# A change to a kernel

A Trainium2 kernel in Tile. Each change is traced through the code before it is run; then its result is given, and at the end why.

## The inputs

From the reference program:

~~~python
D_MODEL = 2048
BATCH = 1
SEQ = 256
DEPTH = 2
N_MIXERS = 2
N_SSD_LAYERS = (DEPTH + 1) // 2
N_DSA_LAYERS = DEPTH // 2
DN_ALPHA = (2.0 * DEPTH) ** 0.25
DN_BETA = (8.0 * DEPTH) ** -0.25
LN_EPS = 1e-5
RMS_EPS = 1e-6
SSD_EXPAND = 2
SSD_D_INNER = SSD_EXPAND * D_MODEL
SSD_HEAD_DIM = 64
SSD_N_HEADS = SSD_D_INNER // SSD_HEAD_DIM
SSD_N_GROUPS = 8
SSD_HEADS_PER_GROUP = SSD_N_HEADS // SSD_N_GROUPS
SSD_D_STATE = 128
SSD_D_CONV = 4
SSD_CHUNK = 256
SSD_CONV_DIM = SSD_D_INNER + 2 * SSD_N_GROUPS * SSD_D_STATE
SSD_IN_DIM = SSD_D_INNER + SSD_CONV_DIM + SSD_N_HEADS
SSD_NORM_GROUP = SSD_D_INNER // SSD_N_GROUPS
DSA_N_HEADS = 32
DSA_HEAD_DIM = 128
DSA_WIDTH = DSA_N_HEADS * DSA_HEAD_DIM
DSA_Q_RANK = 512
DSA_KV_RANK = 256
IDX_N_HEADS = 16
IDX_HEAD_DIM = 64
IDX_TOPK = 256
Q_BLOCK = 128
DSA_IN_DIM = DSA_Q_RANK + DSA_KV_RANK + IDX_HEAD_DIM + IDX_N_HEADS + DSA_WIDTH
kernel_name = 'hybrid_ssd_dsa_deepnorm'
~~~

The reference program's inputs, by name, type and shape:

~~~text
x: float32 [1, 256, 2048]
ssd_w_in: float32 [1, 2048, 10304]
ssd_conv_w: float32 [1, 4, 6144]
ssd_conv_b: float32 [1, 6144]
ssd_dt_bias: float32 [1, 64]
ssd_a_log: float32 [1, 64]
ssd_d_skip: float32 [1, 64]
ssd_norm_g: float32 [1, 4096]
ssd_w_out: float32 [1, 4096, 2048]
dsa_w_in: float32 [1, 2048, 4944]
dsa_q_norm_g: float32 [1, 512]
dsa_kv_norm_g: float32 [1, 256]
dsa_w_uq: float32 [1, 512, 4096]
dsa_w_uk: float32 [1, 32, 256, 128]
dsa_w_uv: float32 [1, 32, 256, 128]
dsa_w_idx_q: float32 [1, 512, 1024]
dsa_w_out: float32 [1, 4096, 2048]
ln_g: float32 [2, 2048]
ln_b: float32 [2, 2048]
~~~

## The kernel

This version passes the check below. Parts that the changes do not touch are left out, as marked.

~~~python
import math
from contextlib import ExitStack
import concourse.bass as bass
import concourse.tile as tile
from concourse import mybir
from concourse.masks import make_identity
from concourse._compat import with_exitstack
F32 = mybir.dt.float32
F32R = mybir.dt.float32r
I32 = mybir.dt.int32
AF = mybir.ActivationFunctionType
ALU = mybir.AluOpType
PSUM = bass.MemoryType.PSUM
P = 128
T = 256
D = 2048
KT = D // P
NG = 8
NH1 = 64
NH2 = 32
NIX = 16
ALPHA = 4.0 ** 0.25
LN_EPS = 1e-5
RMS_EPS = 1e-6
ATT_SCALE = 128.0 ** -0.5
BIG = 1.5e38
GONE = -3.4e38
MAGIC = 1597463007.0
# ... lines 29 to 32 left out
PC_CONV = 0
PC_NORM = 240
PC_SKIP = 272
PC_LNG = 304
PC_LNB = 320
PC_QG = 336
PC_KVG = 340
PC_N = 342
RAW = 3
SPLIT = 4
EARLY = 4
class Unit:
    def __init__(self, src, width, pe):
        self.src, self.width, self.pe = src, width, pe
class Stream:
    def __init__(self, nc, wraw, whi, wlo):
        self.nc, self.wraw, self.whi, self.wlo = nc, wraw, whi, wlo
        self.units, self.starts, self.active = [], {}, []
        self.raws, self.parts = {}, {}
        self.pos = self.ready = 0
        self.limit = 1 << 30
    def add(self, src, width, pe):
        self.units.append(Unit(src, width, pe))
        return len(self.units) - 1
    def side(self, i, gen):
        self.starts.setdefault(i, []).append(gen)
    def load(self, i):
        if i < len(self.units):
            u = self.units[i]
            r = self.wraw.tile([P, 1024], F32, tag="raw", name=f"raw{i}")
            self.nc.sync.dma_start(r[:, :u.width], u.src)
            self.raws[i] = r
    def convert(self, i, eng):
        if i < len(self.units):
            w = self.units[i].width
            r = self.raws.pop(i)
            h = self.whi.tile([P, 1024], F32R, tag="hi", name=f"hi{i}")
            l = self.wlo.tile([P, 1024], F32R, tag="lo", name=f"lo{i}")
            self.nc.scalar.activation(h[:, :w], r[:, :w], AF.Copy)
            eng.tensor_sub(l[:, :w], r[:, :w], h[:, :w].bitcast(F32))
            self.parts[i] = (h, l)
        self.load(i + RAW)
    def convert_to(self, end, eng=None):
        while self.ready < min(end, self.limit):
            self.convert(self.ready, eng or self.nc.vector)
            self.ready += 1
    def run(self, end):
        while self.pos < end:
            i = self.pos
            self.convert_to(i + SPLIT)
            self.units[i].pe(*self.parts.pop(i))
            self.active += [fn(*a) for fn, *a in self.starts.pop(i, [])]
            self.active = [g for g in self.active if next(g, self) is not self]
            self.pos += 1
    def drain(self):
        for g in self.active:
            for _ in g:
                pass
        self.active = []
@with_exitstack
def trunk_kernel(ctx: ExitStack, tc: tile.TileContext, x, xt, w1, wdt, dtp, prm, wo1,
# ... lines 94 to 96 left out
    cpool = ctx.enter_context(tc.tile_pool(name="cpool", bufs=1))
    big = ctx.enter_context(tc.tile_pool(name="big", bufs=1))
    wraw = ctx.enter_context(tc.tile_pool(name="wraw", bufs=RAW))
    whi = ctx.enter_context(tc.tile_pool(name="whi", bufs=SPLIT))
    wlo = ctx.enter_context(tc.tile_pool(name="wlo", bufs=SPLIT))
    dram = ctx.enter_context(tc.tile_pool(name="dram", bufs=1, space=bass.MemoryType.DRAM))
    p_acc = ctx.enter_context(tc.tile_pool(name="p_acc", bufs=3, space=PSUM))
    p_y = ctx.enter_context(tc.tile_pool(name="p_y", bufs=2, space=PSUM))
    p_m = ctx.enter_context(tc.tile_pool(name="p_m", bufs=2, space=PSUM))
    p_s = ctx.enter_context(tc.tile_pool(name="p_s", bufs=1, space=PSUM))
    st = Stream(nc, wraw, whi, wlo)
    v = nc.vector
    def acc_tile(name):
        return p_acc.tile([P, 512], F32, tag="acc", name=name)
    def y_tile(name):
        return p_y.tile([P, 512], F32, tag="y", name=name)
    def m_tile(name):
        return p_m.tile([P, 512], F32, tag="m", name=name)
    def s_tile(name):
        return p_s.tile([P, 512], F32, tag="s", name=name)
    xT = big.tile([P, KT, 2 * T], F32R, tag="A", name="xT")
    scr = big.tile([P, 8192], F32, tag="C", name="scr")
    xr = scr[:, 0:4096].rearrange("p (k t) -> p k t", k=KT)
    w_dt = scr[:, 4096:5120].rearrange("p (k c) -> p k c", k=KT)
    par = cpool.tile([P, PC_N], F32, tag="par", name="par")
    dtb = cpool.tile([NH1, 2], F32, tag="dtb", name="dtb")
    nc.sync.dma_start(xr[:, 0:2, :], xt[:, 0:2, :])
    nc.gpsimd.dma_start(w_dt, wdt)
    nc.sync.dma_start(xr[:, 2:6, :], xt[:, 2:6, :])
    nc.gpsimd.dma_start(xr[:, 6:11, :], xt[:, 6:11, :])
    nc.sync.dma_start(xr[:, 11:16, :], xt[:, 11:16, :])
    nc.gpsimd.dma_start(dtb, dtp)
    nc.gpsimd.dma_start(par, prm)
    ident = cpool.tile([P, P], F32, tag="ident", name="ident")
    make_identity(nc, ident)
    cmask = cpool.tile([P, 384], F32, tag="cmask", name="cmask")
    nc.gpsimd.memset(cmask, 1.0)
    for a, w in ((0, 256), (256, 128)):
        nc.gpsimd.affine_select(out=cmask[:, a:a + w], in_=cmask[:, a:a + w], pattern=[[1, w]],
                                compare_op=ALU.is_ge, fill=0.0, base=0, channel_multiplier=-1)
    sel = cpool.tile([P, 2, 64], F32, tag="sel", name="sel")
    nc.gpsimd.memset(sel, 0.0)
    rowsel = cpool.tile([P, 2, P], F32, tag="rowsel", name="rowsel")
    nc.gpsimd.memset(rowsel, 1.0)
    rstdz = [cpool.tile([P, T], F32, tag=f"rstdz{k}", name=f"rstdz{k}") for k in range(2)]
    for k in range(2):
        nc.gpsimd.memset(sel[:, k, k:k + 1], 1.0 / 512.0)
        nc.gpsimd.affine_select(out=rowsel[:, k, :], in_=rowsel[:, k, :], pattern=[[0, P]],
                                compare_op=ALU.is_equal, fill=0.0, base=-k, channel_multiplier=1)
        nc.gpsimd.memset(rstdz[k], 0.0)
    convh = cpool.tile([P, 240], F32, tag="convh", name="convh")
    yg = [big.tile([P, KT, 2 * T], F32R, tag="B", name="yg0"), None]
    def rsqrt(pool, dst, val, n, w, tag):
        t = pool.tile([n, w], F32, tag=tag, name=tag)
        v.tensor_scalar(t.bitcast(I32), val.bitcast(I32), 1, None, op0=ALU.logical_shift_right)
        v.tensor_scalar(dst.bitcast(I32), t.bitcast(I32), -1, MAGIC, op0=ALU.mult, op1=ALU.add)
        for k in range(3):
            v.tensor_mul(t, dst, dst)
            v.scalar_tensor_tensor(t, t, -0.5, val, op0=ALU.mult, op1=ALU.mult)
            v.scalar_tensor_tensor(dst, t, 1.5, dst, op0=ALU.add, op1=ALU.mult)
            yield
    def rsqrt1(dst, val, t):
        v.tensor_scalar(t.bitcast(I32), val.bitcast(I32), 1, None, op0=ALU.logical_shift_right)
        v.tensor_scalar(dst.bitcast(I32), t.bitcast(I32), -1, MAGIC1, op0=ALU.mult, op1=ALU.add)
        for a in (A0, A1, A2):
            v.tensor_scalar(t, dst, dst, val, op0=ALU.mult, op1=ALU.mult)
            v.scalar_tensor_tensor(dst, t, -3.0 * a * a, dst, op0=ALU.add, op1=ALU.mult)
    def now(gen):
        for _ in gen:
            pass
    ssd = ExitStack()
    sp1 = ssd.enter_context(tc.tile_pool(name="sp1", bufs=1))
    sp2 = ssd.enter_context(tc.tile_pool(name="sp2", bufs=2))
    sp3 = ssd.enter_context(tc.tile_pool(name="sp3", bufs=3))
    acs_d = dram.tile([NH1, T], F32, tag="acs_d", name="acs_d")
    dtk = sp1.tile([P, 2, NH1], F32, tag="dtk", name="dtk")
    ask = sp1.tile([P, 2, NH1], F32, tag="ask", name="ask")
    p_dt = y_tile("p_dt")
    def small(k, n=T):
        return scr[0:NH1, 5120 + T * k:5120 + T * k + n]
    def dt_steps():
        x0, e, s, z, q, dtT, acs = (small(k) for k in range(7))
        an = small(7, 1)
        nc.scalar.activation(x0, p_dt[0:NH1, 0:T], AF.Identity, bias=dtb[:, 0:1])
        nc.scalar.activation(an, dtb[:, 1:2], AF.Exp)
        v.scalar_tensor_tensor(e, x0, -1.0, x0, op0=ALU.mult, op1=ALU.min)
        v.tensor_scalar_mul(an, an, -1.0)
        nc.scalar.activation(e, e, AF.Exp)
        v.tensor_scalar_add(s, e, 2.0)
        v.reciprocal(z, s)
# ... lines 187 to 191 left out
        for c in (15, 13, 11, 9, 7, 5, 3):
            v.scalar_tensor_tensor(q, q, 1.0 / c, z, op0=ALU.add, op1=ALU.mult)
            if c in (11, 5):
                yield
        yield
        v.scalar_tensor_tensor(q, q, 1.0, s, op0=ALU.add, op1=ALU.mult)
        v.tensor_scalar_max(x0, x0, 0.0)
        v.scalar_tensor_tensor(dtT, q, 2.0, x0, op0=ALU.mult, op1=ALU.add)
        v.tensor_scalar_mul(x0, dtT, an)
        v.tensor_tensor_scan(acs, x0, x0, 0.0, ALU.add, ALU.bypass)
        nc.gpsimd.dma_start(acs_d, acs)
        yield
        yield
        pt = m_tile("p_dtt")
        for k, src in enumerate((dtT, acs)):
            for h in range(2):
                o = k * 128 + h * 64
                nc.tensor.transpose(pt[:, o:o + 64], src[:, h * P:(h + 1) * P],
                                    ident[0:NH1, 0:NH1])
        yield
        v.tensor_copy(dtk.rearrange("p a b -> p (a b)"), pt[:, 0:128])
        v.tensor_copy(ask.rearrange("p a b -> p (a b)"), pt[:, 128:256])
        yield
        yg[1] = big.tile([P, KT, 2 * T], F32R, tag="C", name="yg1")
        yield
    def stream_w(half, cell, name):
        def pe(h, l):
            if half == 0:
                cell["ps"] = acc_tile(name)
            ps, src = cell["ps"][:, 0:T], cell["x"][0]
            for k in range(8):
                kt = half * 8 + k
                hk, lk = h[:, k * P:(k + 1) * P], l[:, k * P:(k + 1) * P]
                xh, xl = src[:, kt, 0:T], src[:, kt, T:2 * T]
                nc.tensor.matmul(ps, hk, xh, start=(kt == 0), stop=False)
                nc.tensor.matmul(ps, hk, xl, start=False, stop=False)
                nc.tensor.matmul(ps, lk, xh, start=False, stop=(kt == 15))
        return pe
    G = [dict() for _ in range(NG)]
    MS = {}
    def conv_steps(g, kind, ci, cc, cell):
        ps = cell["ps"]
        acc = sp3.tile([P, T], F32, tag="cacc", name=f"ca{cc}")
        rw = sp3.tile([P, T], F32, tag="craw", name=f"cr{cc}")
        def w(k):
            return convh[:, cc * 5 + k:cc * 5 + k + 1]
        nc.scalar.activation(acc, ps[:, 0:T], AF.Identity, scale=w(3), bias=w(4))
        nc.scalar.activation(rw, ps[:, 0:T], AF.Copy)
        yield
        for k in (2, 1, 0):
            d = 3 - k
            v.scalar_tensor_tensor(acc[:, d:], rw[:, :T - d], w(k), acc[:, d:],
                                   op0=ALU.mult, op1=ALU.add)
        yield
        nc.scalar.activation(rw, acc, AF.Tanh)
        yield
        if kind == "x":
            dst = sp2.tile([P, T], F32, tag="xs", name=f"xs{g}_{ci}", bufs=13)
        else:
            dst = sp1.tile([P, T], F32, tag=kind, name=f"{kind}{g}")
        v.scalar_tensor_tensor(dst, rw, 1.0, acc, op0=ALU.add, op1=ALU.mult)
        G[g][(kind, ci)] = dst
        yield
    def z_steps(g, ci, cell):
        ps = cell["ps"]
        th = sp3.tile([P, T], F32, tag="craw", name=f"zt{g}_{ci}")
        nc.scalar.activation(th, ps[:, 0:T], AF.Tanh, scale=0.5)
        yield
        zs = sp2.tile([P, T], F32, tag="zs", name=f"zs{g}_{ci}", bufs=4)
        v.scalar_tensor_tensor(zs, th, 1.0, ps[:, 0:T], op0=ALU.add, op1=ALU.mult)
        G[g][("z", ci)] = zs
        yield
    def cb_steps(g):
        pm = m_tile(f"cb{g}")
        b, c = G[g][("B", 0)], G[g][("C", 0)]
        nc.tensor.matmul(pm[:, 0:256], b[:, 0:P], c, start=True, stop=True)
        nc.tensor.matmul(pm[:, 256:384], b[:, P:T], c[:, P:T], start=True, stop=True)
        yield
        cm = sp2.tile([P, 384], F32, tag="cbm", name=f"cbm{g}")
        v.tensor_mul(cm, pm[:, 0:384], cmask)
        G[g]["cbm"] = cm
        yield
    def abc_steps(g, c):
        h = g * 8 + 2 * c
        a = sp3.tile([P, 2, T], F32, tag="abc", name=f"abc{h}")
        nc.gpsimd.dma_start(a, acs_d[h:h + 2, :].rearrange("(o h) t -> o h t", o=1)
                            .broadcast_to([P, 2, T]))
        G[g][("abc", c)] = a
        yield
    def m_steps(g, c):
        a = G[g].pop(("abc", c))
        es = []
        for k in range(2):
            hh = g * 8 + 2 * c + k
            e = sp3.tile([P, 384], F32, tag="E", name=f"E{hh}")
            v.tensor_scalar(e[:, 0:256], a[:, k, :], ask[:, 0, hh:hh + 1], 0.0,
                            op0=ALU.subtract, op1=ALU.min)
            v.tensor_scalar(e[:, 256:384], a[:, k, P:T], ask[:, 1, hh:hh + 1], 0.0,
                            op0=ALU.subtract, op1=ALU.min)
            es.append(e)
        yield
        for e in es:
            nc.scalar.activation(e, e, AF.Exp)
        yield
        ms = []
        for k, e in enumerate(es):
            hh = g * 8 + 2 * c + k
            m = sp2.tile([P, 384], F32, tag="M", name=f"M{hh}", bufs=4)
            cm = G[g]["cbm"]
            for s, a, b in ((0, 0, 256), (1, 256, 384)):
                v.scalar_tensor_tensor(m[:, a:b], e[:, a:b], dtk[:, s, hh:hh + 1], cm[:, a:b],
                                       op0=ALU.mult, op1=ALU.mult)
            ms.append(m)
        G[g][("M", c)] = ms
        yield
    def xst_steps(g, half):
        xsT = sp3.tile([P, 2, 2, P], F32, tag="xsT", name=f"xsT{g}_{half}")
        pm = m_tile(f"pxs{g}_{half}")
        for c in (0, 1):
            for s in (0, 1):
                o = (2 * c + s) * P
                nc.tensor.transpose(pm[:, o:o + P],
                                    G[g][("x", 2 * half + c)][:, s * P:(s + 1) * P], ident)
        yield
        nc.scalar.activation(xsT.rearrange("p c s k -> p (c s k)"), pm, AF.Copy)
        G[g][("xsT", half)] = xsT
        yield
    def y_steps(g, c):
        ms = G[g].pop(("M", c))
        py = y_tile(f"y{g}_{c}")
        xsT = G[g][("xsT", c // 2)]
        for s in (0, 1):
            ws = slice(s * 256, 256 + s * 128)
            for k in (0, 1):
                ks = slice(64 * k, 64 * k + 64)
                nc.tensor.matmul(py[ks, s * P:T], xsT[:, c % 2, s, ks], ms[k][:, ws],
                                 start=(s == 0), stop=(s == 1), skip_group_check=True)
        yield
        vt = G[g][("x", c)]
        j = PC_SKIP + g * 4 + c
        v.scalar_tensor_tensor(vt, vt, par[:, j:j + 1], py[:, 0:T], op0=ALU.mult, op1=ALU.add)
        v.tensor_mul(vt, vt, G[g].pop(("z", c)))
        yield
        sq = sp1.tile([P, T], F32, tag="sq", name=f"sq{g}_{c}")
        nc.scalar.activation(sq, vt, AF.Square)
        yield
        yield
        b, k = divmod(g, 2)
        if k == 0 and c == 0:
            MS[b] = s_tile(f"ms{b}")
        nc.tensor.matmul(MS[b][0:64, 0:T], sel[:, k, :], sq,
                         start=(k == 0 and c == 0), stop=(k == 1 and c == 3))
        yield
    def norm_steps(b):
        rs = rstdz[b % 2]
        ms = sp1.tile([2, T], F32, tag="msv", name=f"msv{b}")
        v.tensor_scalar_add(ms, MS[b][0:2, 0:T], 4.0 * RMS_EPS)
        yield from rsqrt(sp1, rs[0:2, :], ms, 2, T, "rq")
        yield
        yield
        pr = m_tile(f"rb{b}")
        for k in (0, 1):
            nc.tensor.matmul(pr[:, k * T:(k + 1) * T], rowsel[:, k, :], rs, start=True, stop=True)
        yield
        rb = sp1.tile([P, 512], F32, tag="rb", name=f"rbs{b}")
        nc.scalar.activation(rb, pr, AF.Copy)
        yield
        fts = {}
        for c in range(10):
            if c > 1:
                cc = 8 * b + c - 2
                dst = yg[cc // 16][:, cc % 16, :]
                v.tensor_sub(dst[:, T:2 * T], fts.pop(c - 2), dst[:, 0:T].bitcast(F32))
            if 0 < c < 9:
                cc = 8 * b + c - 1
                nc.scalar.activation(yg[cc // 16][:, cc % 16, 0:T], fts[c - 1], AF.Copy)
            if c < 8:
                g, cc = 2 * b + c // 4, 8 * b + c
                ft = fts[c] = sp3.tile([P, T], F32, tag="yf", name=f"yf{cc}")
                v.scalar_tensor_tensor(ft, G[g].pop(("x", c % 4)),
                                       par[:, PC_NORM + cc:PC_NORM + cc + 1],
                                       rb[:, (c // 4) * T:(c // 4 + 1) * T],
                                       op0=ALU.mult, op1=ALU.mult)
            yield
    xcell = [xT]
    for g in range(NG):
        for kind, n in (("B", 1), ("C", 1), ("x", 4), ("z", 4)):
            for ci in range(n):
                cell = {"x": xcell}
                for half in range(2):
                    k = len(st.units)
                    i = st.add(w1[k], 1024, stream_w(half, cell, f"acc{k}"))
                if kind == "z":
                    st.side(i, (z_steps, g, ci, cell))
                else:
                    cc = {"x": g * 4 + ci, "B": 32 + g, "C": 40 + g}[kind]
                    st.side(i, (conv_steps, g, kind, ci, cc, cell))
    n_ssd = len(st.units)
    def out_proj(arr, act, name, evac, lead, tail):
        cells = [{} for _ in range(4)]
        def mm(n, kb, h, l, half):
            ps = cells[n]["ps"][half]
            for k in range(2):
                kk = kb * 2 + k
                a = act[kk // 16][:, kk % 16, :]
                ah = a[:, half * P:(half + 1) * P]
                al = a[:, T + half * P:T + (half + 1) * P]
                hs, ls = h[:, k * 512:(k + 1) * 512], l[:, k * 512:(k + 1) * 512]
                nc.tensor.matmul(ps, ah, hs, start=(kk == 0), stop=False)
                nc.tensor.matmul(ps, ah, ls, start=False, stop=False)
                nc.tensor.matmul(ps, al, hs, start=False, stop=(kk == 31))
        held = []
        def unit(n, kb):
            def pe(h, l):
                if kb == 0:
                    mk = (acc_tile, y_tile)[n % 2]
                    cells[n]["ps"] = [mk(f"{name}{n}_{j}") for j in range(2)]
                mm(n, kb, h, l, 0)
                if n == 3 and kb >= 12:
                    held.append((n, kb, h, l))
                    if kb == 15:
                        tail(cells[n], held, mm)
                else:
                    mm(n, kb, h, l, 1)
            i = st.add(arr[n * 16 + kb], 1024, pe)
            if kb == 15 and n < 3:
                for half in range(2):
# ... lines 419 to 428 left out
    L = {}
    def residual(n, half, cell):
        cs = slice(n * 512, (n + 1) * 512)
        rr = L["r"][:, half, cs]
        v.scalar_tensor_tensor(rr, L["x"][:, half, cs], ALPHA, cell["ps"][half],
                               op0=ALU.mult, op1=ALU.add)
        v.bn_stats(L["st"][:, half, n, :], rr)
        yield
# ... lines 437 to 440 left out
    for g in range(NG):
        u = 20 * g
        gap = 5 if g < 7 else 2
        st.side(u + 9, (cb_steps, g))
        st.side(u + 13, (xst_steps, g, 0))
# ... lines 446 to 454 left out
    for a, b in ((0, 2), (2, 6), (6, 11), (11, 16)):
        nc.scalar.activation(xT[:, a:b, 0:T], xr[:, a:b, :], AF.Copy)
        v.tensor_sub(xT[:, a:b, T:2 * T], xr[:, a:b, :], xT[:, a:b, 0:T].bitcast(F32))
    for kt in range(KT):
        nc.tensor.matmul(p_dt[0:NH1, 0:T], w_dt[:, kt, :], xr[:, kt, :],
                         start=(kt == 0), stop=(kt == KT - 1))
    v.tensor_scalar_mul(convh, par[:, PC_CONV:PC_CONV + 240], 0.5)
    st.run(n_ssd + 27)
    ssd.close()
    d1 = ctx.enter_context(tc.tile_pool(name="d1", bufs=1))
    d2 = ctx.enter_context(tc.tile_pool(name="d2", bufs=2))
    rx = big.tile([P, 4, D], F32, tag="A", name="rx")
    L["r"], L["x"] = rx[:, 0:2, :], rx[:, 2:4, :]
    L["st"] = d1.tile([P, 2, 4, 6], F32, tag="st", name="st1")
    for n in range(2):
        cs = slice(n * 1024, (n + 1) * 1024)
        nc.gpsimd.dma_start(L["x"][:, :, cs], x[:, cs].rearrange("(h p) c -> p h c", p=P))
    x1_d = dram.tile([P, 2, D], F32, tag="x1_d", name="x1_d")
    def ln_stats(half):
        mv, rs, ve, t = (d1.tile([P, k], F32, tag=f"{t}{half}", name=f"{t}{half}")
                         for t, k in (("mv", 2), ("rs", 1), ("ve", 1), ("t", 1)))
        v.bn_aggr(mv, L["st"][:, half].rearrange("p a b -> p (a b)"))
        v.tensor_scalar_add(ve, mv[:, 1:2], LN_EPS)
        rsqrt1(rs, ve, t)
        return mv, rs
    X1 = []
    def stream_tok(kb, width, cell, name, held=None):
        def mm(kb, h, l, half):
            ps = cell["ps"][half][:, 0:width]
            for k in range(2):
                kt = kb * 2 + k
                ah = X1[0][:, kt, half * P:(half + 1) * P]
                al = X1[0][:, kt, T + half * P:T + (half + 1) * P]
                hs, ls = h[:, k * width:(k + 1) * width], l[:, k * width:(k + 1) * width]
                nc.tensor.matmul(ps, ah, hs, start=(kt == 0), stop=False)
                nc.tensor.matmul(ps, ah, ls, start=False, stop=False)
                nc.tensor.matmul(ps, al, hs, start=False, stop=(kt == 15))
        def pe(h, l):
            if kb == 0:
                cell["ps"] = [acc_tile(f"{name}{j}") for j in range(2)]
            mm(kb, h, l, 0)
            if held is None:
                mm(kb, h, l, 1)
                return
            held.append((kb, h, l))
            if len(held) == EARLY:
                L["second_half"](0)
                for a in held:
                    mm(*a, 1)
                L["second_half"](1)
        return pe
    GT = {}
    def gate_steps(h, cell):
        ps = cell["ps"]
        th = d2.tile([P, T], F32, tag="og", name=f"gth{h}", bufs=3)
        nc.scalar.activation(th, ps[:, 0:T], AF.Tanh, scale=0.5)
        yield
        g = d2.tile([P, T], F32, tag="gate", name=f"gate{h}", bufs=12)
        v.scalar_tensor_tensor(g, th, 1.0, ps[:, 0:T], op0=ALU.add, op1=ALU.mult)
        GT[h] = g
        yield
    def add_gate(h):
        cell = {"x": xcell}
        for half in range(2):
            i = st.add(wg[h * 2 + half], 1024, stream_w(half, cell, f"g{h}"))
        st.side(i, (gate_steps, h, cell))
    A = {}
    def lat_norm(cell, width, g0, nt, name, dst):
        bs = d1.tile([P, 2, 6], F32, tag=name + "b", name=name + "b")
        mv = d1.tile([P, 2, 2], F32, tag=name + "m", name=name + "m")
        ss = d1.tile([P, 2], F32, tag=name + "s", name=name + "s")
        rs = d1.tile([P, 2], F32, tag=name + "r", name=name + "r")
        ps, tok, dst = cell["ps"], A[name], A[dst]
        for half in range(2):
            nc.scalar.activation(tok[:, half, :], ps[half][:, 0:tok.shape[2]], AF.Copy)
            v.bn_stats(bs[:, half], ps[half][:, 0:width])
        yield
        for half in range(2):
            v.bn_aggr(mv[:, half, :], bs[:, half])
        v.tensor_mul(ss, mv[:, :, 0], mv[:, :, 0])
        v.scalar_tensor_tensor(ss, ss, RMS_EPS, mv[:, :, 1], op0=ALU.add, op1=ALU.add)
        now(rsqrt(d1, rs, ss, P, 2, "sq"))
        for half in range(2):
            v.tensor_scalar_mul(tok[:, half, 0:width], tok[:, half, 0:width], rs[:, half:half + 1])
        yield
        yield
        for q in range(nt // 2):
            pm = m_tile(f"{name}t{q}")
            for k in range(2):
                for half in range(2):
                    o = k * T + half * P
                    c = (2 * q + k) * P
                    nc.tensor.transpose(pm[:, o:o + P], tok[:, half, c:c + P], ident)
            yield
            for k in range(2):
                kt = 2 * q + k
                gs = par[:, g0 + kt:g0 + kt + 1]
                hi, lo = dst[:, kt, 0:T], dst[:, kt, T:2 * T]
                nc.scalar.activation(hi, pm[:, k * T:(k + 1) * T], AF.Copy, scale=gs)
                v.scalar_tensor_tensor(lo, pm[:, k * T:(k + 1) * T], gs, hi.bitcast(F32),
                                       op0=ALU.mult, op1=ALU.subtract)
            yield
    def kidx_steps(cell):
# ... lines 558 to 563 left out
        yield
        pm = m_tile("kdt")
        for half in range(2):
            nc.tensor.transpose(pm[:, half * P:(half + 1) * P], kd[:, half, :], ident)
        yield
        for k in range(2):
            ks = slice(64 * k, 64 * k + 64)
            v.tensor_copy(A["kp"][ks, k, :], pm[ks, 0:T])
        yield
    cells = {"kv": {}, "q": {}}
    held = []
    for kb in range(8):
        i = st.add(wcq[kb], 1024, stream_tok(kb, 512, cells["q"], "qp",
                                             held if kb < EARLY else None))
    st.side(i, (lat_norm, cells["q"], 512, PC_QG, 4, "q", "cqT"))
    for kb in range(8):
        i = st.add(wkv[kb], 672, stream_tok(kb, 336, cells["kv"], "kvp"))
    st.side(i, (lat_norm, cells["kv"], 256, PC_KVG, 2, "kv", "ckvT"))
    st.side(i, (kidx_steps, cells["kv"]))
    gates = iter(range(NH2))
    for _ in range(3):
        add_gate(next(gates))
    def idx_pe(q, cell):
        def pe(h, l):
            cell["ps"] = acc_tile(f"ix{q}")
            for k in range(2):
                ps = cell["ps"][:, k * T:(k + 1) * T]
                for kt in range(4):
                    o = (k * 4 + kt) * P
                    nc.tensor.matmul(ps, h[:, o:o + P], cqT[:, kt, 0:T], start=(kt == 0), stop=False)
                    nc.tensor.matmul(ps, h[:, o:o + P], cqT[:, kt, T:2 * T], start=False, stop=False)
                    nc.tensor.matmul(ps, l[:, o:o + P], cqT[:, kt, 0:T], start=False, stop=(kt == 3))
        return pe
    def idx_steps(q, cell):
        qx = A["qx"][:, q]
        nc.scalar.activation(qx.rearrange("p a b -> p (a b)"), cell["ps"], AF.Copy)
        yield
        yield
# ... lines 602 to 604 left out
        for k in range(2):
            c = 2 * q + k
            pa = y_tile(f"sa{c}")
            pb = m_tile(f"sb{c}")
            nc.tensor.matmul(pa, qx[:, k, P:T], kp.rearrange("p a b -> p (a b)"),
                             start=True, stop=True)
            nc.tensor.matmul(pb[:, 0:T], qx[:, k, 0:P], kp[:, :, 0:P], start=True, stop=True)
            ra, rb = A["ra"][:, k], A["rb"][:, k]
            yield
            nc.scalar.activation(ra, pa, AF.Relu)
            nc.scalar.activation(rb, pb[:, 0:T], AF.Relu)
            for j in range(2):
                hd = 2 * c + j
                v.scalar_tensor_tensor(sc[:, 128:384], ra[:, j * T:(j + 1) * T],
                                       wi[:, 1, hd:hd + 1], sc[:, 128:384],
                                       op0=ALU.mult, op1=ALU.add)
                v.scalar_tensor_tensor(sc[:, 0:128], rb[:, j * P:(j + 1) * P],
                                       wi[:, 0, hd:hd + 1], sc[:, 0:128],
                                       op0=ALU.mult, op1=ALU.add)
        yield
    def top_steps():
        sc = A["sc"]
        for k in range(8):
            for j, (a, b) in enumerate(((0, 128), (128, 384))):
                m8 = d2.tile([P, 8], F32, tag=f"m8{j}", name=f"m8_{k}_{j}")
                v.max(m8, sc[:, a:b])
                v.match_replace(sc[:, a:b], m8, sc[:, a:b], GONE)
            if k % 2:
                yield
        v.tensor_scalar(mb, sc, -3.2e38, -BIG, op0=ALU.is_gt, op1=ALU.mult)
        v.tensor_add(mb, mb, A["cb"])
        yield
    for q in range(4):
        cell = {}
        i = st.add(wix[q], 1024, idx_pe(q, cell))
        st.side(i, (idx_steps, q, cell))
    st.side(i + 5, (top_steps,))
    for _ in range(3):
        add_gate(next(gates))
    PR = {}
    def pair_a(p):
        def pe(h, l):
            pk, pv = acc_tile(f"k{p}"), acc_tile(f"v{p}")
            for k in range(2):
                ps = pk[:, k * T:(k + 1) * T]
                for ct in range(2):
                    o = ct * 256 + k * P
                    nc.tensor.matmul(ps, h[:, o:o + P], ckvT[:, ct, 0:T], start=(ct == 0), stop=False)
                    nc.tensor.matmul(ps, h[:, o:o + P], ckvT[:, ct, T:2 * T], start=False, stop=False)
                    nc.tensor.matmul(ps, l[:, o:o + P], ckvT[:, ct, 0:T], start=False, stop=(ct == 1))
            for s in range(2):
                ps = pv[:, s * T:(s + 1) * T]
                for ct in range(2):
                    o = 512 + ct * 256
                    ch = ckvT[:, ct, s * P:(s + 1) * P]
                    cl = ckvT[:, ct, T + s * P:T + (s + 1) * P]
                    nc.tensor.matmul(ps, ch, h[:, o:o + T], start=(ct == 0), stop=False)
                    nc.tensor.matmul(ps, ch, l[:, o:o + T], start=False, stop=False)
                    nc.tensor.matmul(ps, cl, h[:, o:o + T], start=False, stop=(ct == 1))
            PR[p] = {"pk": pk, "pv": pv}
        return pe
    def pair_b(p):
        def pe(h, l):
            pq = acc_tile(f"q{p}")
            for k in range(2):
                ps = pq[:, k * T:(k + 1) * T]
                for kt in range(4):
                    o = (k * 4 + kt) * P
                    nc.tensor.matmul(ps, h[:, o:o + P], cqT[:, kt, 0:T], start=(kt == 0), stop=False)
                    nc.tensor.matmul(ps, h[:, o:o + P], cqT[:, kt, T:2 * T], start=False, stop=False)
                    nc.tensor.matmul(ps, l[:, o:o + P], cqT[:, kt, 0:T], start=False, stop=(kt == 3))
            PR[p]["pq"] = pq
        return pe
    def evac_steps(p, names):
        for nm in names:
            t = d2.tile([P, 2, T], F32, tag="h" + nm, name=f"h{nm}{p}", bufs=3)
            nc.scalar.activation(t.rearrange("p a b -> p (a b)"), PR[p]["p" + nm], AF.Copy)
            PR[p][nm] = t
        yield
    def head_steps(h):
        p, k = divmod(h, 2)
        qT, kT, vv = PR[p]["q"][:, k, :], PR[p]["k"][:, k, :], PR[p]["v"]
        pl = y_tile(f"lg{h}")
        nc.tensor.matmul(pl[:, 0:128], qT[:, 0:P], kT[:, 0:P], start=True, stop=True)
        nc.tensor.matmul(pl[:, 128:384], qT[:, P:T], kT, start=True, stop=True)
        yield
        lg = d2.tile([P, 384], F32, tag="lg", name=f"lgs{h}")
        mx = d2.tile([P, 2], F32, tag="mx", name=f"mx{h}")
        sm = d2.tile([P, 2], F32, tag="sm", name=f"sm{h}")
        rn = d2.tile([P, 2], F32, tag="rn", name=f"rn{h}")
        parts = ((0, 0, 128), (1, 128, 384))
        for j, a, b in parts:
            v.tensor_tensor_reduce(out=lg[:, a:b], in0=pl[:, a:b], in1=mb[:, a:b],
                                   scale=-ATT_SCALE, scalar=3.0e38, op0=ALU.add, op1=ALU.min,
                                   accum_out=mx[:, j:j + 1])
        yield
        for j, a, b in parts:
            nc.scalar.activation(lg[:, a:b], lg[:, a:b], AF.Exp, scale=-1.0,
                                 bias=mx[:, j:j + 1], accum_out=sm[:, j:j + 1])
        yield
        v.reciprocal(rn, sm)
        for j, a, b in parts:
            v.tensor_scalar(lg[:, a:b], lg[:, a:b], rn[:, j:j + 1], 0.5,
                            op0=ALU.mult, op1=ALU.mult)
        yield
        yield
        pt = m_tile(f"pt{h}")
        for a in (0, 128, 256):
            nc.tensor.transpose(pt[:, a:a + 128], lg[:, a:a + 128], ident)
        yield
        prT = d2.tile([P, 384], F32, tag="prT", name=f"prT{h}")
        nc.scalar.activation(prT, pt[:, 0:384], AF.Copy)
        yield
        yield
        po = y_tile(f"o{h}")
        nc.tensor.matmul(po[:, 0:T], vv[:, 0, k * P:(k + 1) * P], prT[:, 0:256],
                         start=True, stop=False)
        nc.tensor.matmul(po[:, P:T], vv[:, 1, k * P:(k + 1) * P], prT[:, 256:384],
                         start=False, stop=True)
        yield
        og = d2.tile([P, T], F32, tag="og", name=f"og{h}", bufs=3)
        v.tensor_mul(og, po[:, 0:T], GT.pop(h))
        if h == 0:
            OG.append(big.tile([P, KT, 2 * T], F32R, tag="A", name="og0"))
        if h == 16:
            OG.append(big.tile([P, KT, 2 * T], F32R, tag="C", name="og1"))
        dst = OG[h // 16][:, h % 16, :]
# ... lines 732 to 736 left out
    OG = []
    left = NH2 - 6
    for p in range(NH2 // 2):
        src = wab[2 * p]
# ... lines 741 to 747 left out
        for _ in range(n):
            add_gate(next(gates))
    n_heads = len(st.units)
    def residual2(n, half, cell):
        cs = slice(n * 512, (n + 1) * 512)
        rr = L["r"][:, half, cs]
        v.scalar_tensor_tensor(rr, rr, ALPHA, cell["ps"][half], op0=ALU.mult, op1=ALU.add)
        v.bn_stats(L["st"][:, half, n, :], rr)
        yield
    out_proj(wo2, OG, "o2_", residual2, 13, lambda *a: L["tail2"](*a))
    pts = {}
    def normed(half):
        mv, rs = ln_stats(half)
        for n in range(4):
            s = L["r"][:, half, n * 512:(n + 1) * 512]
            v.tensor_scalar(s, s, mv[:, 0:1], rs, op0=ALU.subtract, op1=ALU.mult)
    def turn(half, q):
        pts[half, q] = pm = (m_tile, m_tile, s_tile, y_tile)[q](f"x1t{half}{q}")
        for j in range(4):
            kt = 4 * q + j
            nc.tensor.transpose(pm[:, j * P:(j + 1) * P], L["r"][:, half, kt * P:(kt + 1) * P],
                                ident)
    def put(half, q):
        t = d2.tile([P, 4, P], F32, tag="hv", name=f"x1f{half}{q}", bufs=3)
        for j in range(4):
            kt = 4 * q + j
            gs, bs = (par[:, c + kt:c + kt + 1] for c in (PC_LNG, PC_LNB))
            nc.scalar.activation(t[:, j, :], pts[half, q][:, j * P:(j + 1) * P], AF.Identity,
                                 scale=gs, bias=bs)
        hi, lo = (X1[0][:, 4 * q:4 * q + 4, o + half * P:o + (half + 1) * P] for o in (0, T))
        v.tensor_copy(hi, t)
        v.tensor_sub(lo, t, hi.bitcast(F32))
    def tail1(cell, held, mm):
        now(residual(3, 0, cell))
        normed(0)
        X1.append(big.tile([P, KT, 2 * T], F32R, tag="B", name="x1T"))
# ... lines 784 to 802 left out
    def second_half(k):
        if k == 0:
            for q in range(4):
                turn(1, q)
        for q in range(2 * k, 2 * k + 2):
            put(1, q)
        st.limit = 1 << 30
# ... lines 810 to 812 left out
    sC = big.tile([P, 8192], F32, tag="C", name="sC")
    o = [0]
    def area(*shape):
        n = math.prod(shape)
        t = sC[:, o[0]:o[0] + n]
        o[0] += n
        if len(shape) == 2:
            t = t.rearrange("p (a b) -> p a b", a=shape[0])
        elif len(shape) == 3:
            t = t.rearrange("p (a b c) -> p a b c", a=shape[0], b=shape[1])
        return t
# ... lines 824 to 826 left out
    ckvT = d1.tile([P, 2, 2 * T], F32R, tag="ckvT", name="ckvT")
    cqT = d1.tile([P, 4, 2 * T], F32R, tag="cqT", name="cqT")
    A.update(ckvT=ckvT, cqT=cqT)
    mb = d1.tile([P, 384], F32, tag="mb", name="mb")
# ... lines 831 to 833 left out
        nc.gpsimd.affine_select(out=A["cb"][:, a:a + w], in_=A["cb"][:, a:a + w],
                                pattern=[[-1, w]], compare_op=ALU.is_ge, fill=-BIG, base=b,
                                channel_multiplier=1)
    nc.gpsimd.tensor_copy(A["sc"], A["cb"])
    st.run(n_o1 + EARLY)
    for n in range(4):
        cs = slice(n * 512, (n + 1) * 512)
        gb = [d2.tile([P, 512], F32, tag=t, name=f"gb{n}_{t}", bufs=3) for t in ("hk", "hq")]
        for k in range(2):
            nc.gpsimd.dma_start(gb[k], lnr[k:k + 1, cs].broadcast_to([P, 512]))
        for half in range(2):
# ... lines 845 to 848 left out
    def last(cell, held, mm):
        def stats(half):
            now(residual2(3, half, cell))
            mv, rs = ln_stats(half)
            nm = d1.tile([P, 1], F32, tag=f"nm{half}", name=f"nm{half}")
            v.scalar_tensor_tensor(nm, mv[:, 0:1], -1.0, rs, op0=ALU.mult, op1=ALU.mult)
            return mv, rs, nm
        def finish(half, n, on_v, mv, rs, nm):
            cs = slice(n * 512, (n + 1) * 512)
            s = L["r"][:, half, cs]
            if on_v:
                v.scalar_tensor_tensor(s, s, mv[:, 0:1], gbf[:, 0, cs],
                                       op0=ALU.subtract, op1=ALU.mult)
                v.scalar_tensor_tensor(s, s, rs, gbf[:, 1, cs], op0=ALU.mult, op1=ALU.add)
            else:
                nc.scalar.activation(s, s, AF.Identity, scale=rs, bias=nm)
                nc.gpsimd.tensor_mul(s, s, gbf[:, 0, cs])
                nc.gpsimd.tensor_add(s, s, gbf[:, 1, cs])
            nc.sync.dma_start(out[half * P:(half + 1) * P, cs], s)
# ... lines 868 to 880 left out
    fin = big.tile([P, 4, D], F32, tag="B", name="fin")
# ... lines 882 to 888 left out
    def blocks(w, cols):
        k, n = w.shape
        w = w.reshape(k // 256, 2, P, n // cols, cols).transpose(3, 0, 2, 1, 4)
        return w.reshape(-1, P, 2 * cols)
    def columns(w):
        n = w.shape[1]
        return w.reshape(2, 8, P, n // P, P).transpose(3, 0, 2, 1, 4).reshape(-1, P, 1024)
    def chan(a):
        a = a.reshape((-1, P) + a.shape[1:])
        return np.swapaxes(a, 0, 1).reshape(P, -1)
# ... lines 899 to 911 left out
    def pairs(w, nk):
        return w.reshape(nk, P, 16, 256).transpose(2, 1, 0, 3)
# ... lines 914 to 933 left out
def kernel(**inputs):
# ... lines 935 to 941 left out
    for name, a in _arrays({k: _np.asarray(a) for k, a in inputs.items()}).items():
        a = _np.ascontiguousarray(a)
        arrays[f"in_{name}_dram"] = a
        args.append(nc.dram_tensor(f"in_{name}_dram", a.shape, _mybir.dt.from_np(a.dtype), kind="ExternalInput").ap())
    args.append(nc.dram_tensor("out_0_dram", (T, D), _mybir.dt.float32, kind="ExternalOutput").ap())
# ... lines 947 to 951 left out
~~~

## The check

Each version is built for the chip and then run in the instruction-level simulator with its race detector on. The run must end, and the outputs must be finite and agree with the reference within bounds. A version can fail by a data race, a semaphore race, a deadlock, NaN or inf, wrong values, a read of memory that it has not written, or a refusal by the build. The simulator fills memory that was never written with NaN and refuses most reads of bytes that still belong to an earlier tile. Tile gives a tile its slot at its first write; tiles of one tag take their slots in the order in which the code first writes them, while other ready work may be reordered; a deadlock over slots is found when the kernel is built.

## Change 1, to the kernel above

~~~diff
--- before.py
+++ after.py
@@ -136,14 +136,8 @@
                                 compare_op=ALU.is_ge, fill=0.0, base=0, channel_multiplier=-1)
     sel = cpool.tile([P, 2, 64], F32, tag="sel", name="sel")
     nc.gpsimd.memset(sel, 0.0)
-    rowsel = cpool.tile([P, 2, P], F32, tag="rowsel", name="rowsel")
-    nc.gpsimd.memset(rowsel, 1.0)
-    rstdz = [cpool.tile([P, T], F32, tag=f"rstdz{k}", name=f"rstdz{k}") for k in range(2)]
     for k in range(2):
         nc.gpsimd.memset(sel[:, k, k:k + 1], 1.0 / 512.0)
-        nc.gpsimd.affine_select(out=rowsel[:, k, :], in_=rowsel[:, k, :], pattern=[[0, P]],
-                                compare_op=ALU.is_equal, fill=0.0, base=-k, channel_multiplier=1)
-        nc.gpsimd.memset(rstdz[k], 0.0)
     convh = cpool.tile([P, 240], F32, tag="convh", name="convh")
     yg = [big.tile([P, KT, 2 * T], F32R, tag="B", name="yg0"), None]
     def rsqrt(pool, dst, val, n, w, tag):
@@ -154,7 +148,6 @@
             v.tensor_mul(t, dst, dst)
             v.scalar_tensor_tensor(t, t, -0.5, val, op0=ALU.mult, op1=ALU.mult)
             v.scalar_tensor_tensor(dst, t, 1.5, dst, op0=ALU.add, op1=ALU.mult)
-            yield
     def rsqrt1(dst, val, t):
         v.tensor_scalar(t.bitcast(I32), val.bitcast(I32), 1, None, op0=ALU.logical_shift_right)
         v.tensor_scalar(dst.bitcast(I32), t.bitcast(I32), -1, MAGIC1, op0=ALU.mult, op1=ALU.add)
@@ -170,7 +163,7 @@
     sp3 = ssd.enter_context(tc.tile_pool(name="sp3", bufs=3))
     acs_d = dram.tile([NH1, T], F32, tag="acs_d", name="acs_d")
     dtk = sp1.tile([P, 2, NH1], F32, tag="dtk", name="dtk")
-    ask = sp1.tile([P, 2, NH1], F32, tag="ask", name="ask")
+    nas = sp1.tile([P, 2, NH1], F32, tag="nas", name="nas")
     p_dt = y_tile("p_dt")
     def small(k, n=T):
         return scr[0:NH1, 5120 + T * k:5120 + T * k + n]
@@ -210,23 +203,27 @@
                                     ident[0:NH1, 0:NH1])
         yield
         v.tensor_copy(dtk.rearrange("p a b -> p (a b)"), pt[:, 0:128])
-        v.tensor_copy(ask.rearrange("p a b -> p (a b)"), pt[:, 128:256])
+        v.tensor_scalar_mul(nas.rearrange("p a b -> p (a b)"), pt[:, 128:256], -1.0)
         yield
         yg[1] = big.tile([P, KT, 2 * T], F32R, tag="C", name="yg1")
         yield
+    def mm3(ps, hk, lk, both, first, last):
+        nc.tensor.matmul(ps, hk, both, start=first, stop=False, skip_group_check=True)
+        nc.tensor.matmul(ps[:, 0:T], lk, both[:, 0:T], start=False, stop=last,
+                         skip_group_check=True)
     def stream_w(half, cell, name):
         def pe(h, l):
             if half == 0:
                 cell["ps"] = acc_tile(name)
-            ps, src = cell["ps"][:, 0:T], cell["x"][0]
             for k in range(8):
-                kt = half * 8 + k
-                hk, lk = h[:, k * P:(k + 1) * P], l[:, k * P:(k + 1) * P]
-                xh, xl = src[:, kt, 0:T], src[:, kt, T:2 * T]
-                nc.tensor.matmul(ps, hk, xh, start=(kt == 0), stop=False)
-                nc.tensor.matmul(ps, hk, xl, start=False, stop=False)
-                nc.tensor.matmul(ps, lk, xh, start=False, stop=(kt == 15))
+                kt, ks = half * 8 + k, slice(k * P, (k + 1) * P)
+                mm3(cell["ps"], h[:, ks], l[:, ks], cell["x"][0][:, kt, :], kt == 0, kt == 15)
         return pe
+    def halves(dst, ps):
+        nc.scalar.activation(dst, ps[:, T:2 * T], AF.Copy)
+        yield
+        v.tensor_add(dst, ps[:, 0:T], dst)
+        yield
     G = [dict() for _ in range(NG)]
     MS = {}
     def conv_steps(g, kind, ci, cc, cell):
@@ -235,8 +232,8 @@
         rw = sp3.tile([P, T], F32, tag="craw", name=f"cr{cc}")
         def w(k):
             return convh[:, cc * 5 + k:cc * 5 + k + 1]
-        nc.scalar.activation(acc, ps[:, 0:T], AF.Identity, scale=w(3), bias=w(4))
-        nc.scalar.activation(rw, ps[:, 0:T], AF.Copy)
+        yield from halves(rw, ps)
+        nc.scalar.activation(acc, rw, AF.Identity, scale=w(3), bias=w(4))
         yield
         for k in (2, 1, 0):
             d = 3 - k
@@ -254,11 +251,12 @@
         yield
     def z_steps(g, ci, cell):
         ps = cell["ps"]
+        zs = sp2.tile([P, T], F32, tag="zs", name=f"zs{g}_{ci}", bufs=4)
+        yield from halves(zs, ps)
         th = sp3.tile([P, T], F32, tag="craw", name=f"zt{g}_{ci}")
-        nc.scalar.activation(th, ps[:, 0:T], AF.Tanh, scale=0.5)
-        yield
-        zs = sp2.tile([P, T], F32, tag="zs", name=f"zs{g}_{ci}", bufs=4)
-        v.scalar_tensor_tensor(zs, th, 1.0, ps[:, 0:T], op0=ALU.add, op1=ALU.mult)
+        nc.scalar.activation(th, zs, AF.Tanh, scale=0.5)
+        yield
+        v.scalar_tensor_tensor(zs, th, 1.0, zs, op0=ALU.add, op1=ALU.mult)
         G[g][("z", ci)] = zs
         yield
     def cb_steps(g):
@@ -284,23 +282,15 @@
         for k in range(2):
             hh = g * 8 + 2 * c + k
             e = sp3.tile([P, 384], F32, tag="E", name=f"E{hh}")
-            v.tensor_scalar(e[:, 0:256], a[:, k, :], ask[:, 0, hh:hh + 1], 0.0,
-                            op0=ALU.subtract, op1=ALU.min)
-            v.tensor_scalar(e[:, 256:384], a[:, k, P:T], ask[:, 1, hh:hh + 1], 0.0,
-                            op0=ALU.subtract, op1=ALU.min)
+            nc.scalar.activation(e[:, 0:256], a[:, k, :], AF.Exp, bias=nas[:, 0, hh:hh + 1])
+            nc.scalar.activation(e[:, 256:384], a[:, k, P:T], AF.Exp, bias=nas[:, 1, hh:hh + 1])
             es.append(e)
-        yield
-        for e in es:
-            nc.scalar.activation(e, e, AF.Exp)
         yield
         ms = []
         for k, e in enumerate(es):
             hh = g * 8 + 2 * c + k
             m = sp2.tile([P, 384], F32, tag="M", name=f"M{hh}", bufs=4)
-            cm = G[g]["cbm"]
-            for s, a, b in ((0, 0, 256), (1, 256, 384)):
-                v.scalar_tensor_tensor(m[:, a:b], e[:, a:b], dtk[:, s, hh:hh + 1], cm[:, a:b],
-                                       op0=ALU.mult, op1=ALU.mult)
+            v.scalar_tensor_tensor(m, e, 1.0, G[g]["cbm"], op0=ALU.min, op1=ALU.mult)
             ms.append(m)
         G[g][("M", c)] = ms
         yield
@@ -309,11 +299,14 @@
         pm = m_tile(f"pxs{g}_{half}")
         for c in (0, 1):
             for s in (0, 1):
-                o = (2 * c + s) * P
+                o = (2 * s + c) * P
                 nc.tensor.transpose(pm[:, o:o + P],
                                     G[g][("x", 2 * half + c)][:, s * P:(s + 1) * P], ident)
         yield
-        nc.scalar.activation(xsT.rearrange("p c s k -> p (c s k)"), pm, AF.Copy)
+        h0 = g * 8 + 4 * half
+        v.tensor_mul(xsT.rearrange("p s c (k q) -> p s (c k) q", k=2),
+                     pm.rearrange("p (s h q) -> p s h q", s=2, h=4),
+                     dtk[:, :, h0:h0 + 4].unsqueeze(3).broadcast_to([P, 2, 4, 64]))
         G[g][("xsT", half)] = xsT
         yield
     def y_steps(g, c):
@@ -324,7 +317,7 @@
             ws = slice(s * 256, 256 + s * 128)
             for k in (0, 1):
                 ks = slice(64 * k, 64 * k + 64)
-                nc.tensor.matmul(py[ks, s * P:T], xsT[:, c % 2, s, ks], ms[k][:, ws],
+                nc.tensor.matmul(py[ks, s * P:T], xsT[:, s, c % 2, ks], ms[k][:, ws],
                                  start=(s == 0), stop=(s == 1), skip_group_check=True)
         yield
         vt = G[g][("x", c)]
@@ -343,18 +336,23 @@
                          start=(k == 0 and c == 0), stop=(k == 1 and c == 3))
         yield
     def norm_steps(b):
-        rs = rstdz[b % 2]
-        ms = sp1.tile([2, T], F32, tag="msv", name=f"msv{b}")
-        v.tensor_scalar_add(ms, MS[b][0:2, 0:T], 4.0 * RMS_EPS)
-        yield from rsqrt(sp1, rs[0:2, :], ms, 2, T, "rq")
-        yield
-        yield
-        pr = m_tile(f"rb{b}")
-        for k in (0, 1):
-            nc.tensor.matmul(pr[:, k * T:(k + 1) * T], rowsel[:, k, :], rs, start=True, stop=True)
-        yield
-        rb = sp1.tile([P, 512], F32, tag="rb", name=f"rbs{b}")
-        nc.scalar.activation(rb, pr, AF.Copy)
+        ms = sp1.tile([2, T], F32, tag="ms", name=f"msv{b}")
+        nc.scalar.activation(ms, MS[b][0:2, 0:T], AF.Copy)
+        md, rd = (dram.tile([2, T], F32, tag=t, name=f"{t}{b}") for t in ("ms_d", "rs_d"))
+        nc.gpsimd.dma_start(md, ms)
+        col = sp1.tile([P, 4], F32, tag="col", name=f"col{b}")
+        rcl = sp1.tile([P, 4], F32, tag="rcl", name=f"rcl{b}")
+        nc.gpsimd.dma_start(col, md.rearrange("g (q j) -> (g q) j", j=4))
+        yield
+        yield
+        yield
+        v.tensor_scalar_add(col, col, 4.0 * RMS_EPS)
+        rsqrt(sp1, rcl, col, P, 4, "rq")
+        nc.gpsimd.dma_start(rd.rearrange("g (q j) -> (g q) j", j=4), rcl)
+        rb = sp1.tile([P, 2, T], F32, tag="rb", name=f"rbs{b}")
+        nc.gpsimd.dma_start(rb, rd.rearrange("(o g) t -> o g t", o=1).broadcast_to([P, 2, T]))
+        yield
+        yield
         yield
         fts = {}
         for c in range(10):
@@ -370,9 +368,10 @@
                 ft = fts[c] = sp3.tile([P, T], F32, tag="yf", name=f"yf{cc}")
                 v.scalar_tensor_tensor(ft, G[g].pop(("x", c % 4)),
                                        par[:, PC_NORM + cc:PC_NORM + cc + 1],
-                                       rb[:, (c // 4) * T:(c // 4 + 1) * T],
-                                       op0=ALU.mult, op1=ALU.mult)
+                                       rb[:, c // 4, :], op0=ALU.mult, op1=ALU.mult)
             yield
+            if b < 3:
+                yield
     xcell = [xT]
     for g in range(NG):
         for kind, n in (("B", 1), ("C", 1), ("x", 4), ("z", 4)):
@@ -506,11 +505,12 @@
     GT = {}
     def gate_steps(h, cell):
         ps = cell["ps"]
+        g = d2.tile([P, T], F32, tag="gate", name=f"gate{h}", bufs=12)
+        yield from halves(g, ps)
         th = d2.tile([P, T], F32, tag="og", name=f"gth{h}", bufs=3)
-        nc.scalar.activation(th, ps[:, 0:T], AF.Tanh, scale=0.5)
-        yield
-        g = d2.tile([P, T], F32, tag="gate", name=f"gate{h}", bufs=12)
-        v.scalar_tensor_tensor(g, th, 1.0, ps[:, 0:T], op0=ALU.add, op1=ALU.mult)
+        nc.scalar.activation(th, g, AF.Tanh, scale=0.5)
+        yield
+        v.scalar_tensor_tensor(g, th, 1.0, g, op0=ALU.add, op1=ALU.mult)
         GT[h] = g
         yield
     def add_gate(h):
@@ -533,7 +533,7 @@
             v.bn_aggr(mv[:, half, :], bs[:, half])
         v.tensor_mul(ss, mv[:, :, 0], mv[:, :, 0])
         v.scalar_tensor_tensor(ss, ss, RMS_EPS, mv[:, :, 1], op0=ALU.add, op1=ALU.add)
-        now(rsqrt(d1, rs, ss, P, 2, "sq"))
+        rsqrt(d1, rs, ss, P, 2, "sq")
         for half in range(2):
             v.tensor_scalar_mul(tok[:, half, 0:width], tok[:, half, 0:width], rs[:, half:half + 1])
         yield
~~~

### Trace

1. Hunks in order.
 - Setup: drops `rowsel` and `rstdz`; `sel` stays.
 - `rsqrt`: loses its `yield`, so it becomes a plain function.
 - `ask` becomes `nas` (sp1), holding the negated cumulative sum.
 - `mm3` and `stream_w`: a 512-column matmul plus a 256-column one into an `acc` bank. `halves` folds the two halves.
 - `conv_steps`, `z_steps`: take `halves`; tags `craw`, `cacc`, `zs`.
 - `m_steps`: Exp with bias `nas`, clamp after it; `dtk` no longer used here.
 - `xst_steps`: order becomes (s, c), multiplied by `dtk`; `y_steps` index follows.
 - `norm_steps`: DRAM tiles `ms_d`, `rs_d`; sp1 tiles `ms`, `col`, `rcl`, `rb`; extra yields for b<3.
 - `gate_steps`: `halves`, tag `gate`. `lat_norm`: direct `rsqrt` call.

2. `mm3`. `both` is `cell["x"][0][:, kt, :]`, 512 columns: hi in 0:256, lo in 256:512. `ps` is a [P, 512] fp32 tile of 2048 bytes, exactly one bank, and 512 columns is the limit the Trainium skill's PSUM page gives for one matmul. At kt=0 the first matmul has start=True, clears the bank's bits and overwrites all 512 columns. The `lk` matmul has start=False on 0:256, where the bits are now set, so it adds. At kt=1, a middle kt=7 and kt=15 (half=1, k=7), start=False adds everywhere. Columns 0:256 end as hk·xh + lk·xh, and 256:512 as hk·xl. Only 0:256 sees stop=True; does that matter? The PSUM page says the last flag has no effect on hardware, and `skip_group_check=True` is the form `y_steps` already uses for its columns 0:128, which also end without a stop.

3. `halves`. ScalarE copies `ps[:, T:2 * T]` into `dst`; one step later VectorE does `v.tensor_add(dst, ps[:, 0:T], dst)`, with one PSUM input and one SBUF input. The two accesses share a bank, but the second reads the `dst` that the first writes, so Tile orders them. Slots: with end unit i, reads are emitted at i and i+1. Among SSD units the next `acc` tiles begin at i+1, i+3 and i+5, and only the one at i+5 takes this slot of three. The reads precede it.

4. `conv_steps` now runs copy (i), add (i+1), Identity (i+2), taps (i+3), tanh (i+4), `dst` (i+5). A `craw` tile lives from i to i+5; the fourth in sequence is first written at i+6, so three slots suffice. `cacc` lives from i+2 to i+5, shorter. The taps read the summed `rw`, and `acc` is formed from that `rw`, so the arithmetic is as before.

5. Does a later `G` entry break a printed consumer? For group base u, C ends at u+3 and is stored at u+8; `cb_steps` starts at u+9. x0 ends at u+5 and is stored at u+10; x1 at u+12; `xst_steps` half 0 starts at u+13. Both hold. z3 ends at u+19 and is stored at u+22, against u+20 before. The starts of `xst_steps` half 1, `m_steps`, `y_steps` and `norm_steps` sit in lines 446 to 454, left out, so this slack cannot be confirmed.

6. `z_steps` and `gate_steps`. `zs` is written at step 1 and stays the tile's own value until (tanh+1)·z overwrites it; ins and out match exactly. `th` is first written two steps later and read one step after that. `gate` has 12 slots and takes its slot one step earlier; `GT[h]` is set two steps later. The loop placing the remaining 26 gates is partly left out; six gates are queued before it.

7. `xst_steps`. Transposes put (s, c) at o=(2s+c)·128: offsets 0, 256, 128, 384 in loop order, filling all 512 columns. `pm` as (s, h, q) has h=2c+k. `dtk[:, :, h0:h0+4]` with h0=8g+4·half gives head 8g+4·half+2c+k, the same `hh` that `m_steps` uses for its c'=2·half+c. Each operand has free dims [2, 4, 64], three at most, which the Trainium skill's DVE scalar-operand page gives as the tensor_tensor layout's pattern size. Only `pm` is in PSUM. `y_steps` reads `xsT[:, s, c % 2, ks]`, matching the new order. Partition is the source token, so moving dt from `M` to `xsT` preserves the contraction.

8. Is `dtk` written before this earlier reader? For g=0 the multiply is emitted at unit 14. `dt_steps` writes `dtk` on its seventh printed step, plus any left-out yields, and its start is left out. Nothing printed contradicts the order.

9. `m_steps`. The exponent is a − as, unclamped, then min(e, 1)·mask. For causal entries the value is at most 1, so results agree. For t<s the difference is positive, over at most 127 steps of −dt·A, and Exp exceeds fp32 above about 88.7. Could inf arise? It would need a mean dt·|A| near 0.7 in some head. The input draw is not printed. Should it arise, min(inf, 1)=1 times mask 0 is 0, so nothing non-finite reaches `M`. The old code clamped first and could not produce it, so this remains the open hazard under "on the way".

10. `norm_steps`. `ms` [2, 256] goes to `md`, is read back as [(g q), j]: 2·64=128 rows of 4. `rsqrt` fills all of `rcl` [P, 4]; the same mapping writes all 512 values of `rd`, and `rb` broadcasts them as [P, 2, T]. `rb[:, c // 4, :]` is group 2b + c//4, correct. The Trainium skill's DMA page says one queue does not order a dependent DMA, so a completion wait is needed; these are Tile tiles in `dram`, whose dependences Tile turns into waits, as with `acs_d`. The first `c` step is step 7, against step 8 before, so b=3 finishes one step sooner for `out_proj`. For b=0 the last pop is step 21; reuse of `rb` comes at the next norm, after those reads in the group pattern.

11. x slots: 13. The fourteenth x is stored at u=60, end 67, so unit 72; norm 0 frees x0 at its seventh step and one more every two steps, the same pace as new x's at 72, 74, 76. The norm start is left out.

12. `rsqrt` contains no `yield` now, and both printed callers call it directly. `kidx_steps` is partly left out. Removed names have no printed reader. SBUF shrinks overall.

13. Weighing. No printed line yields a race, unwritten read or illegal operand. The riskiest new access is the unclamped Exp, closed for values by `op0=ALU.min, op1=ALU.mult` on the mask; an intermediate inf stays possible, and the unseen start units come second. The forecast is a pass.

Verdict before the run: it passes the check (chance of passing: 66 in 100).

### Result

The version produced NaN or inf.

~~~text
NonfiniteError: dt.float32@abc6_819_set:[[512, 128], [1, 256]]_acted has 1 nonfinite elements, 0.0030517578125%
~~~

## Trying a fix

Step 9 found this. `abc6` holds heads 6 and 7; row step 512 with count 256 is `a[:, k, :]`, and 1 of 32768 elements is 0.00305%. `AF.Exp` with bias `nas` overflowed before `op0=ALU.min`. The exponent needs its bound beforehand, in both diagonal blocks.

~~~diff
--- before.py
+++ after.py
@@ -283,6 +283,9 @@
             hh = g * 8 + 2 * c + k
             e = sp3.tile([P, 384], F32, tag="E", name=f"E{hh}")
-            nc.scalar.activation(e[:, 0:256], a[:, k, :], AF.Exp, bias=nas[:, 0, hh:hh + 1])
-            nc.scalar.activation(e[:, 256:384], a[:, k, P:T], AF.Exp, bias=nas[:, 1, hh:hh + 1])
+            for s, o in ((0, 0), (1, 256)):
+                v.tensor_scalar(e[:, o:o + P], a[:, k, s * P:(s + 1) * P],
+                                nas[:, s, hh:hh + 1], 0.0, op0=ALU.add, op1=ALU.min)
+                nc.scalar.activation(e[:, o:o + P], e[:, o:o + P], AF.Exp)
+            nc.scalar.activation(e[:, P:T], a[:, k, P:T], AF.Exp, bias=nas[:, 0, hh:hh + 1])
             es.append(e)
         yield
~~~

Positive differences occur only in `e[:, 0:128]` and `e[:, 256:384]`, where a target may precede its source; both are now capped at 0 before Exp. In `e[:, 128:256]` every target follows its source, so the fused bias stays finite. No tile, slot or yield is added, and the pieces cover all 384 columns once. The remaining risk is a later fault in the rewritten norm or gates that the early stop hid. Chance of passing: 84 in 100.

The patched version passed the check.

The run confirms that bounding the exponent before `AF.Exp` cures the fault for the check, though the patched version was not run on a chip. The later tiles raised nothing either. Given up is part of the fused form: only `e[:, 128:256]` keeps bias `nas` in its Exp, while each diagonal block takes one more VectorE instruction. The clamp to 1.0 stays, now nearly idle.

## Why change 1 failed

The deciding rule comes from the check: a version fails by NaN or inf, and the message shows that this is applied at the Exp itself, not to the outputs alone. Before the change, `op0=ALU.subtract, op1=ALU.min` with 0.0 bounded every exponent first, masked entries included. By the code, min(inf, 1)·0 is 0, so a chip's output would likely be unharmed (not run).

On a chip. Only the checker objects to this; by the code and the pages no harm to the result on a chip follows (not run).

The trace in hindsight. Step 9 found the mechanism and noted that the old clamp came first. Step 13 then called the unclamped Exp "closed for values by `op0=ALU.min, op1=ALU.mult`" while admitting that an intermediate inf stayed possible. That answers the question of wrong values only. The check lists NaN or inf as a failure of its own, and the Exp result is already inf before any later instruction clamps it.

What was left open is whether some head's decay is strong enough. The removed lines gave reason for doubt: they bounded the exponent for all inputs, and nothing in the new code did.

Of the steps that carry the rest of the change, the offsets in step 7 and the first `c` step counted in step 10 hold. The patched version keeps both and passed.

To carry over. When a change moves a clamp from before an Exp to after it, bound the exponent over the masked entries too, because a check on intermediates sees the overflow even though min and mask later erase it.
